# A change to a kernel

A Trainium2 kernel in raw Bass. Each change is traced through the code before it is run; then its result is given, and at the end why.

## The inputs

From the reference program:

~~~python
D_MODEL = 2048
BATCH = 1
SEQ = 256
DEPTH = 2
GRID_W = 64
CTX_LEN = 256
HEAD_DIM = 128
BLOCK = 128
ROPE_THETA = 10000.0
EPS = 1e-6
NEG_INF = -1e30
A_HEADS = 8
A_KV_HEADS = 2
A_GROUP = A_HEADS // A_KV_HEADS
WINDOW = 128
A_WIDTH = A_HEADS * HEAD_DIM
A_KV = A_KV_HEADS * HEAD_DIM
B_WIDTH = 1024
HYENA_ORDER = 2
HYENA_BANDS = 16
HYENA_EMB = 1 + 2 * HYENA_BANDS
HYENA_HID = 64
SHORT_CONV = 3
DECAY_TARGET = 1e-2
DECAY_MAX = abs(math.log(DECAY_TARGET)) / 0.3
DECAY_MIN = abs(math.log(DECAY_TARGET)) / 1.5
C_HEADS = 8
C_KV_HEADS = 2
C_GROUP = C_HEADS // C_KV_HEADS
C_WIDTH = C_HEADS * HEAD_DIM
C_KV = C_KV_HEADS * HEAD_DIM
M_HEADS = 8
Q_LORA = 512
KV_LORA = 256
NOPE_DIM = 128
ROPE_DIM = 64
V_DIM = 128
QK_DIM = NOPE_DIM + ROPE_DIM
M_WIDTH = M_HEADS * V_DIM
BRANCH = A_WIDTH + B_WIDTH
EVEN_SPLIT = (A_WIDTH, A_KV, A_KV, 3 * B_WIDTH, BRANCH)
ODD_SPLIT = (C_WIDTH, C_KV, C_KV, Q_LORA, KV_LORA, ROPE_DIM, BRANCH)
EVEN_IN = sum(EVEN_SPLIT)
~~~

The reference program's inputs, by name, type and shape:

~~~text
x: float32 [1, 256, 2048]
c: float32 [1, 2048]
ctx: float32 [1, 256, 2048]
c_ctx: float32 [2048]
ada_w: float32 [2, 2048, 6144]
ada_b: float32 [2, 6144]
norm_g: float32 [2, 2048]
w_out: float32 [2, 2048, 2048]
ev_w_in: float32 [1, 2048, 6656]
ev_qn_g: float32 [1, 128]
ev_kn_g: float32 [1, 128]
ev_sink: float32 [1, 8]
ev_conv_w: float32 [1, 3, 3072]
ev_conv_b: float32 [1, 3072]
hy_w1: float32 [1, 33, 64]
hy_b1: float32 [1, 64]
hy_f1: float32 [1, 64]
hy_w2: float32 [1, 64, 64]
hy_b2: float32 [1, 64]
hy_f2: float32 [1, 64]
hy_w3: float32 [1, 64, 4096]
hy_bias: float32 [1, 2, 1024]
od_w_in: float32 [1, 2048, 4416]
od_qn_g: float32 [1, 128]
od_kn_g: float32 [1, 128]
od_cq_g: float32 [1, 512]
od_ckv_g: float32 [1, 256]
od_wuq: float32 [1, 512, 1536]
od_wukv: float32 [1, 256, 2048]
od_mq_g: float32 [1, 192]
od_mk_g: float32 [1, 192]
~~~

## The kernel

This version passes the check below. Parts that the changes do not touch are left out, as marked.

~~~python
from contextlib import ExitStack
import numpy as np
import concourse.bass as bass
from concourse import mybir
ACT = mybir.ActivationFunctionType
ALU = mybir.AluOpType
AX = mybir.AxisListType
F32 = mybir.dt.float32
F32R = mybir.dt.float32r
P = 128
D = 2048
SEQ = 256
CTX = 256
T = SEQ + CTX
KT = D // P
# ... lines 16 to 55 left out
            "od_kr": np.ascontiguousarray(odd[:, 2304:2368].reshape(KT, P, 64).transpose(1, 0, 2)).reshape(P, KT * 64)}
def token_columns(a):
    h = np.concatenate([a["x"][0], a["ctx"][0]], axis=0)
    return {"hT": np.ascontiguousarray(h.T.reshape(KT, P, T).transpose(1, 0, 2))}
def modulation_tiles(a):
    first = a["ada_w"][0][:, :2 * D].reshape(4, 4, P, 2, 4, 512)
    first = first.transpose(4, 3, 0, 2, 1, 5)[:, ::-1]
    rest = np.stack([a["ada_w"][layer][:, 1024 * n:1024 * (n + 1)].reshape(KT, P, 1024) for layer, n in ADA_CHUNKS])
    return {"ada_first": np.ascontiguousarray(first).reshape(ADA_PIECES, P, 2048), "ada_rest": rest}
IN_TILES = ("ev_w_in", "od_w_in", "w_out", "ada_w", "x", "ctx")
IN_ROWS = ("ada_b", "norm_g", "ev_conv_w", "ev_conv_b", "ev_qn_g", "ev_kn_g", "od_qn_g", "od_kn_g", "od_cq_g",
           "od_ckv_g", "od_mq_g", "od_mk_g", "c", "c_ctx", "hy_b1", "hy_f1", "hy_b2", "hy_f2", "hy_w1", "hy_w2", "pos")
def shape_constants():
    f32 = np.float32
    c = {}
    eye = np.eye(P, dtype=f32)
    batch = np.zeros((P, 240), f32)
    batch[:, 112:128] = 1.0
    pick = np.zeros((P, 8, P), f32)
    for j in range(8):
        pick[16 * j, j, :] = 1.0
    swap128 = np.zeros((P, P), f32)
    swap64 = np.zeros((P, P), f32)
    blocks64 = np.zeros((P, P), f32)
    for m in range(P):
        swap128[(m + 64) % P, m] = 1.0
        swap64[(m // 64) * 64 + (m % 64 + 32) % 64, m] = 1.0
        blocks64[(m // 64) * 64:(m // 64) * 64 + 64, m] = 1.0
    def rope(n_rot):
        rows = SEQ // GRID_W
        row = np.repeat(np.arange(rows), GRID_W).astype(f32)
        col = np.tile(np.arange(GRID_W), rows).astype(f32)
        n_freq = n_rot // 4
        inv = (f32(THETA) ** (-np.arange(n_freq, dtype=f32) / f32(n_freq))).astype(f32)
        ang = np.concatenate([row[:, None] * inv, col[:, None] * inv], axis=-1).astype(f32)
        cos, sin = np.cos(ang).T.astype(f32), np.sin(ang).T.astype(f32)
        cc, ss = np.concatenate([cos, cos]), np.concatenate([-sin, sin])
        reps = P // n_rot
        return np.tile(cc, (reps, 1)), np.tile(ss, (reps, 1))
    ch, sh = rope(HD)
    cr, sr = rope(64)
    q = np.arange(SEQ)
    bad = np.abs(q[:, None] - q[None, :]) > 128
    mask = np.where(bad, f32(NEG_INF), f32(0)).astype(f32).reshape(2, P, SEQ).transpose(1, 0, 2).reshape(P, 2 * SEQ)
    c["core"] = np.concatenate(
        [eye, np.ones((P, P), f32), batch, np.zeros((P, 16), f32), pick.reshape(P, -1), swap128, swap64, blocks64,
         ch, sh, cr, sr, mask], axis=1).astype(f32)
    L = SEQ
    t = np.arange(L)[:, None].astype(np.float64)
    theta = np.pi * (2 * np.arange(L)[None, :] + 1) / (2 * L)
    tau = np.arange(P)[:, None].astype(np.float64) - (L - 1) / 2
    def pairs(cos, sin):
        return np.stack([cos.reshape(-1, 2, P), sin.reshape(-1, 2, P)], axis=2).reshape(-1, 4, P)
    lag = pairs(np.cos(t * theta), np.sin(t * theta)).reshape(2, P, 4 * P).transpose(1, 0, 2)
    centred = pairs(np.cos(tau * theta), np.sin(tau * theta))
    c["lag"] = np.ascontiguousarray(lag.reshape(P, 2 * 4 * P)).astype(f32)
    c["fwd"] = np.ascontiguousarray(centred.reshape(P, 4 * P)).astype(f32)
    c["inv"] = np.ascontiguousarray(centred.transpose(2, 1, 0).reshape(P, 4 * P) / L).astype(f32)
    pos = np.arange(L, dtype=f32)
    tn = pos / f32(L - 1)
    bands = np.linspace(1e-4, BANDS - 1, BANDS, dtype=f32)
    ang = (f32(2.0 * np.pi / L) * pos[:, None] * bands[None, :]).astype(f32)
    z = np.concatenate([tn[:, None], np.cos(ang), -np.sin(ang)], axis=-1).astype(f32)
    c["pos"] = np.ascontiguousarray(z.T)
    lo, hi = abs(np.log(1e-2)) / 1.5, abs(np.log(1e-2)) / 0.3
    deltas = np.linspace(hi, lo, BW, dtype=f32)
# ... lines 122 to 128 stand in the diff
    b = Plan()
    base = 16512
    at = {}
    for region, size in (("U", 65536), ("HL", 32768), ("RAW", 16384), ("EX", 8192), ("ADA", 24576), ("S", 47104), ("C", 13824),
                         ("V", 4352)):
        at[region] = base
        base += size
    assert base <= 229368
    def put(name, region, offset, shape, dt=F32):
        t = nc.alloc_sbuf_tensor_at(name, shape, dt, offset=at[region] + offset)
        return t
    K = 1024
    b.xh = put("xh", "U", 0, [P, 2, KT, 256], F32R)
    b.xl = put("xl", "U", 32 * K, [P, 2, KT, 256], F32R)
    b.wh = put("wh", "HL", 0, [P, 2, D], F32R)
    b.wl = put("wl", "HL", 16 * K, [P, 2, D], F32R)
    b.raw = put("raw", "RAW", 0, [P, 2, D])
    b.ada_acc = put("ada_acc", "ADA", 0, [P, 2, 2, 1024])
    b.ada_w = put("ada_w", "ADA", 16 * K, [P, 2, 1024])
    b.core = put("core", "C", 0, [P, 3456])
    b.cols = put("cols", "V", 0, [P, 280])
    b.ada = put("ada", "V", 1120, [P, 2, 2, 48])
    b.gain = put("gain", "V", 1888, [P, 2, KT])
    b.cond = put("cond", "V", 2016, [P, KT, 2])
    b.sink = put("sink", "V", 2144, [P, HEADS])
    b.nsink = put("nsink", "V", 2176, [P, HEADS])
    b.small = put("small", "V", 2208, [P, 4])
    b.mx = put("mx", "V", 2240, [P, 2])
    b.nb = put("nb", "V", 2272, [P, 2])
    b.rowsum = put("rowsum", "V", 2304, [P, 2])
    b.es = put("es", "V", 2336, [P, 2])
    b.den = put("den", "V", 2368, [P, 2])
    b.rden = put("rden", "V", 2400, [P, 2])
    b.condt = put("condt", "V", 2432, [P, 32])
    b.ada_part = put("ada_part", "V", 3584, [P, 2, 32])
    b.quads = put("quads", "V", 3840, [P, 32])
    b.rows = put("rows", "U", 0, [P, 3, P])
    b.mlpw = put("mlpw", "U", 2 * K, [64, 384])
    b.zpos, b.w1, b.w2 = b.mlpw[0:33, 0:256], b.mlpw[0:33, 256:320], b.mlpw[:, 320:384]
    b.mlp0 = put("mlp0", "U", 4 * K, [64, 256])
    b.mlp1 = put("mlp1", "U", 5 * K, [64, 256])
    b.mlp3 = put("mlp3", "U", 6 * K, [64, 256])
    b.w3 = [put(f"w3_{o}", "U", (8 + 16 * o) * K, [P, BW]) for o in range(2)]
    b.xsq = [put(f"xsq{h}", "U", (16 + 32 * h) * K, [P, 4, T]) for h in range(2)]
    b.decay = put("decay", "U", 40 * K, [P, 2, BW])
    b.flt = put("flt", "U", 56 * K, [P, 4, 512])
    b.kstage = put("kstage", "HL", 0, [P, 2, 4, 512])
    b.flt_s = put("flt_s", "HL", 16 * K, [P, 2, 512])
    b.flt_d = put("flt_d", "HL", 20 * K, [P, 2, 512])
    b.flt_abs = put("flt_abs", "HL", 24 * K, [P, 4, 512])
    b.hybias = put("hybias", "C", 10 * K, [1, 512])
    b.lag = put("lag", "EX", 4 * K, [P, 2, 512])
    ring = [put(f"ada_ring{i}", "ADA", 8 * i * K, [P, 2048]) for i in range(3)] + [put("ada_ring3", "C", 2 * K, [P, 2048])]
    b.ada_ring = [r[:].rearrange("p (h k n) -> p h k n", h=2, k=2) for r in ring]
    b.ada_ring.append(put("ada_ring4", "U", 12 * K, [P, 2, 4096])[:, :, 0:1024].rearrange("p h (k n) -> p h k n", k=2))
    b.condw = put("condw", "S", 32 * K, [P, KT, 32])
    b.mlp2 = put("mlp2", "S", 34 * K, [P, 256])
    b.sabs = put("sabs", "S", 36 * K, [P, 512])
    b.arow = put("arow", "S", 38 * K, [P, 2, 512])
    b.sqrow = put("sqrow", "S", 42 * K, [P, 512])
    b.tap = put("tap", "S", 44 * K, [1, 512])
    b.inv_sum = put("inv_sum", "V", 3968, [P, 2, 8])
    b.hT = put("hT", "S", 0, [P, KT, T])
    b.nsq = put("nsq", "EX", 4 * K, [P, T])
    b.nsum = put("nsum", "EX", 6 * K, [P, T])
    b.nrs = put("nrs", "V", 4032, [P, 8])
    b.nri = put("nri", "V", 4064, [P, 4])
    b.ntmp = put("ntmp", "S", 36 * K, [P, 4, T])
    b.nu = put("nu", "EX", 0, [P, 2, T])
    b.cz = put("cz", "S", 0, [P, 2, T])
    b.cx1 = put("cx1", "S", 4 * K, [P, 2, T])
    b.cx2 = put("cx2", "S", 8 * K, [P, 2, T])
    b.ztok = put("ztok", "S", 12 * K, [P, 4, 256])
    b.spec = put("spec", "S", 16 * K, [P, 4, 2, 256])
    b.prod = put("prod", "S", 24 * K, [P, 2, 512])
    b.kf = put("kf", "S", 28 * K, [P, 2, 4, 256])
    b.fwd = put("fwd", "S", 36 * K, [P, 4, P])
    b.inv = put("inv", "S", 38 * K, [P, 4, P])
    b.fold = put("fold", "S", 40 * K, [P, 2, 2, 2, P])
    b.odd = put("odd", "S", 44 * K, [P, 2, 2, P])
    b.sq = put("sq", "S", 0, [P, 2, T])
    b.qk = [put(f"qk{kv}", "S", (4 + 10 * kv) * K, [P, 5, T]) for kv in range(KV)]
    b.rq = put("rq", "V", 2560, [P, GROUP, 4])
    b.qscale = put("qscale", "V", 2624, [P, KV, GROUP * 4])
    b.nqscale = put("nqscale", "V", 2752, [P, KV, GROUP * 4])
    b.vtok = put("vtok", "S", 24 * K, [P, 2, 4, HD])
    b.sgate = put("sgate", "S", 28 * K, [P, 4, T])
    b.prob = put("prob", "S", 36 * K, [P, 2, T])
    b.probT = put("probT", "S", 40 * K, [P, 4, 256])
    b.ost = put("ost", "S", 44 * K, [P, 2, 256])
    b.th = put("th", "EX", 0, [P, 2, T])
    b.hout = put("hout", "EX", 0, [P, 2, T])
    b.rs = put("rs", "EX", 4 * K, [P, T])
    b.vpre = put("vpre", "EX", 6 * K, [P, T])
# ... lines 223 to 229 stand in the diff
    b.ckv = put("ckv", "S", 0, [P, 2, T])
    b.kgqa = put("kgqa", "S", 4 * K, [P, KV, T])
    b.krpre = put("krpre", "S", 8 * K, [P, T])
    b.vpre1 = put("vpre1", "S", 10 * K, [P, KV, T])
    b.vmla = put("vmla", "S", 16 * K, [P, 4, 1024])
    b.qr = put("qr", "S", 32 * K, [P, 4, 256])
    b.kr = put("kr", "S", 36 * K, [P, T])
    b.qrx = put("qrx", "S", 38 * K, [P, 4, P])
    b.prob1 = put("prob1", "S", 40 * K, [P, 2, T])
    b.rs1 = put("rs1", "S", 44 * K, [P, T])
    b.silu = put("silu", "S", 44 * K, [P, 2, 256])
    b.silu0 = put("silu0", "U", 60 * K, [P, 2, 256])
    b.qo = put("qo", "ADA", 0, [P, 16, 256])
    b.ckvh = put("ckvh", "ADA", 16 * K, [P, 2, T], F32R)
    b.ckvl = put("ckvl", "ADA", 20 * K, [P, 2, T], F32R)
    b.probT1 = put("probT1", "EX", 0, [P, 4, 256])
    b.sq1 = put("sq1", "EX", 4 * K, [P, 2, T])
    b.rope1 = put("rope1", "V", 2560, [P, 256])
    b.vgqa = put("vgqa", "U", 16 * K, [P, KV, 4, HD])
    b.cq = put("cq", "U", 20 * K, [P, 4, 256])
    b.cqh = put("cqh", "U", 24 * K, [P, 4, 256], F32R)
    b.cql = put("cql", "U", 28 * K, [P, 4, 256], F32R)
    at_col = 0
    views = {}
    for name, width in (("ident", P), ("ones", P), ("batch", 256), ("pick", 8 * P), ("swap128", P), ("swap64", P),
                    ("blocks64", P), ("ch", 256), ("sh", 256), ("cr", 256), ("sr", 256), ("mask", 512)):
        views[name] = b.core[:, at_col:at_col + width]
        at_col += width
    b.ident, b.ones, b.batch = views["ident"], views["ones"], views["batch"]
    b.pick = views["pick"].rearrange("p (j m) -> p j m", j=8)
    b.swap128, b.swap64, b.blocks64 = views["swap128"], views["swap64"], views["blocks64"]
    b.ch, b.sh, b.cr, b.sr = views["ch"], views["sh"], views["cr"], views["sr"]
    b.mask = views["mask"].rearrange("p (q k) -> p q k", q=2)
    return b
COL = {"ada_b": 0, "norm_g": 96, "conv_w": 128, "conv_b": 200, "ev_qn": 224, "ev_kn": 225, "od_qn": 226,
       "od_kn": 227, "cq": 228, "ckv": 232, "mq_n": 234, "mk_n": 235, "mq_r": 236, "mk_r": 237, "c": 238,
       "c_ctx": 254, "b1": 270, "f1": 271, "b2": 272, "f2": 273, "ev_qn_sw": 274, "ev_kn_sw": 275, "od_qn_sw": 276,
       "od_kn_sw": 277}
ADA_PIECES = 32
ADA_RING = 5
ADA_GROUPS = 8
ADA_GROUP_STORES = 12
ADA_CHUNKS = [(0, 4), (0, 5)] + [(1, n) for n in range(6)]
def ada_both(chunk):
    layer, n = ADA_CHUNKS[chunk]
    return layer == 0 or n < 4
def ada_piece(nc, dve, b, s, p):
    chunk, k = p // KT, p % KT
    acc = b.ada_acc[:, chunk % 2]
    w = b.ada_w[:, p % 2, :]
    dve.wait_ge(s.ada_landed[p % 2], 16 * (p // 2 + 1))
    both = ada_both(chunk)
    if k == 0:
        if chunk >= 2:
            dve.wait_ge(s.ada_folded, ada_folds(chunk - 2))
        ins = nc.vector.tensor_scalar(acc[:, 0, :], w, b.cond[:, k, 0:1], None, ALU.mult)
    else:
        dve.wait_ge(s.ada_lat, p if both else sum(16 for c in range(chunk) if ada_both(c)))
        if not both:
            dve.wait_ge(s.ada_used, p)
        ins = nc.vector.scalar_tensor_tensor(out=acc[:, 0, :], in0=w, scalar=b.cond[:, k, 0:1], in1=acc[:, 0, :],
                                             op0=ALU.mult, op1=ALU.add)
    if not both:
        ins.then_inc(s.ada_used, 1)
        if k == KT - 1:
            ada_fold(nc, dve, b, s, chunk)
# ... lines 296 to 348 left out
def filter_stage(tick):
    for f, first in enumerate(FILTER_TICK):
# ... lines 351 to 363 left out
def start_block(nc, blk, b, s, ps, g):
# ... lines 365 to 407 left out
    def _(pe):
# ... lines 409 to 434 left out
        def filters(f, stage):
            o, c = f // 2, f % 2
            if stage == 0:
# ... lines 438 to 441 left out
                for n, i in enumerate((0, 2, 1, 3)):
# ... lines 443 to 505 left out
        for n, (i, k) in enumerate(PAIR_REST):
# ... lines 507 to 583 left out
    def _(dve):
# ... lines 585 to 650 left out
        def modulation(grp):
            j, shifts = divmod(grp, 2)
            dve.wait_ge(s.ada_summed, grp + 1)
            at = 4 * j if shifts else KT + 4 * j
            turned = ps[6].rearrange("p (i q w) -> p w i q", i=4, q=4)[:, 0:2]
            chain(v.tensor_reduce(b.ada[:, 0, :, at:at + 4], turned, AX.X, ALU.add))
            v.tensor_tensor(b.ada[:, 0, :, at:at + 4], b.ada[:, 0, :, at:at + 4],
                            b.cols[:, at:at + 4].unsqueeze(1).to_broadcast([P, 2, 4]), ALU.add).then_inc(s.ada_stored, 1)
            if not shifts:
                dve.wait_ge(s.ada_stored, 3 * j + 1)
                gains = b.cols[:, COL["norm_g"] + 4 * j:COL["norm_g"] + 4 * j + 4]
                v.scalar_tensor_tensor(out=b.gain[:, :, 4 * j:4 * j + 4], in0=b.ada[:, 0, :, at:at + 4], scalar=1.0,
                                       in1=gains.unsqueeze(1).to_broadcast([P, 2, 4]), op0=ALU.add,
                                       op1=ALU.mult).then_inc(s.ada_stored, 1)
        def split(j):
            for k in range(4 * j, 4 * j + 4):
# ... lines 667 to 671 left out
                v.tensor_copy(b.xh[:, :, k, :], u).then_inc(s.norm_high, 1)
                dve.wait_ge(s.norm_high, k + 1)
                v.tensor_tensor(b.xl[:, :, k, :], u, b.xh[:, :, k, :].bitcast(F32), ALU.subtract).then_inc(s.norm_low, 1)
# ... lines 675 to 707 left out
def norm_block(nc, blk, b, s, ps, g, t):
# ... lines 709 to 715 left out
    def _(pool):
        for k in range(KT):
            pool.wait_ge(s.norm_shifted, 2 * KT + 2 * (k + 1))
            nc.gpsimd.tensor_copy(b.xh[:, :, k, :], b.nu[:, k % 2, :].rearrange("p (v t) -> p v t", v=2)).then_inc(
# ... lines 720 to 765 left out
    def _(dve):
# ... lines 767 to 775 left out
        for k in range(KT + 2):
# ... lines 777 to 780 left out
            if k >= 2:
                j = k - 2
                dve.wait_ge(s.norm_high, KT + j + 1)
                v.tensor_tensor(b.xl[:, :, j, :], b.nu[:, j % 2, :].rearrange("p (v t) -> p v t", v=2),
                                b.xh[:, :, j, :].bitcast(F32), ALU.subtract).then_inc(s.norm_low, 1)
# ... lines 786 to 812 left out
def pair_product(nc, pe, b, s, t, i, k, bank, high, low):
# ... lines 814 to 817 left out
    nc.tensor.matmul(out, wh[:, k, :], b.xh[:, :, k, :], start=(k == 0), stop=False)
    nc.tensor.matmul(out, wl[:, k, :], b.xh[:, :, k, :], start=False, stop=False)
    pe.wait_ge(s.norm_low, low)
    return nc.tensor.matmul(out, wh[:, k, :], b.xl[:, :, k, :], start=False, stop=(k == KT - 1))
def product(nc, pe, b, s, t, bank, first=0, count=2, ready=None):
# ... lines 823 to 827 left out
    if ready is not None:
        pe.wait_ge(s.lo_done, t + 1)
        for k in range(KT):
            pe.wait_ge(ready[0], k + 1)
            nc.tensor.matmul(out, wh[:, k, :], b.xh[:, seg, k, :], start=(k == 0), stop=False)
            nc.tensor.matmul(out, wl[:, k, :], b.xh[:, seg, k, :], start=False, stop=False)
            pe.wait_ge(ready[1], k + 1)
            last = nc.tensor.matmul(out, wh[:, k, :], b.xl[:, seg, k, :], start=False, stop=(k == KT - 1))
        last.then_inc(s.proj_done, 1)
        return
    for k in range(KT):
        nc.tensor.matmul(out, wh[:, k, :], b.xh[:, seg, k, :], start=(k == 0), stop=False)
        nc.tensor.matmul(out, wh[:, k, :], b.xl[:, seg, k, :], start=False, stop=False)
    pe.wait_ge(s.lo_done, t + 1)
    for k in range(KT):
        last = nc.tensor.matmul(out, wl[:, k, :], b.xh[:, seg, k, :], start=False, stop=(k == KT - 1))
# ... lines 844 to 850 left out
def ada_pieces(i):
    return (ADA_L0 + 2 * i, ADA_L0 + 2 * i + 1) if i < L0_TILES - 1 else ()
def l0_tile(i):
    if i < A0:
        g, r = divmod(i, 6)
        return "conv", (3584, 1536, 2560)[r // 2] + 256 * g + P * (r % 2)
    if i < GB:
        kv, r = divmod(i - A0, 10)
        if r == 0:
            return "norm", 1024 + P * kv
        if r == 1:
            return "v", 1280 + P * kv
        if r < 6:
            return "norm", P * (4 * kv + r - 2)
        return "gate", 4608 + P * (4 * kv + r - 6)
    return "gate", 4608 + 1024 + P * (i - GB)
def l0_weights(g, i):
    col = l0_tile(i)[1]
    return g.ev_tiles[col // P].rearrange("p (k n) -> p k n", k=KT)
def out_weights(g, layer, i):
    return g.out_tiles[layer, i].rearrange("p (k n) -> p k n", k=KT)
def l0_drains(i):
    kinds = [l0_tile(j)[0] for j in range(i + 1)]
    by_act = sum(k in ("norm", "v") for k in kinds)
    return by_act, len(kinds) - by_act
def layer0_block(nc, blk, b, s, banks, ps, g):
    t0 = 0
    view2 = lambda ap: ap.rearrange("p (v t) -> p v t", t=256)
    view2v = lambda ap: ap.rearrange("p (v t) -> p v t", t=P)
    @blk.sync
    def _(sp):
        sp.wait_ge(s.ada_summed, ADA_GROUPS)
        sp.wait_ge(s.norm_shifted, 2 * KT)
        sp.dma_start(b.fwd[:], g.fwd.rearrange("p (a c) -> p a c", a=4)).then_inc(s.core_in, 16)
        sp.dma_start(b.inv[:], g.inv.rearrange("p (a c) -> p a c", a=4)).then_inc(s.core_in, 16)
        sp.dma_start(b.core[:, 4 * P:3456], g.core[:, 4 * P:3456]).then_inc(s.core_in, 16)
        for i in range(L0_TILES):
            if i >= 4:
                load_raw(sp, b, s, i, l0_weights(g, i), (KT, P))
            if i == 0 or (i < A0 and i > 2 and i % 6 == 2):
                grp = i // 6
                if grp > 0:
                    sp.wait_ge(s.spec_mul, 16 * grp)
                for o in range(2):
                    sp.dma_start(b.kf[:, o], g.kf_d[o, grp // 2, :, :, 256 * (grp % 2):256 * (grp % 2) + 256]).then_inc(
                        s.kf_in, 16)
            if i - 4 >= 3 and (i - 4) % 6 == 3 and (i - 4) // 6 <= GROUPS:
                grp = (i - 4) // 6 - 1
                if 0 <= grp < GROUPS:
                    for c in range(2):
                        sp.wait_ge(s.mixed, 4 * grp + 3 + c)
                        sp.dma_start(g.oraw_d[2 * grp + c], b.hout[:, c, :]).then_inc(s.oraw_out, 16)
            u = attention_unit(i - 4)
            if u is not None:
                store_unit(sp, b, s, g, u)
            if i >= GB + 2:
                store_gated(sp, b, s, g, i - 2 - GB)
            if i in (GB - 2, GB - 1):
                load_mixed(sp, b, s, g, i - GB + 2)
            if GB + 2 <= i < GB + 8:
                load_mixed(sp, b, s, g, i - GB)
        load_raw(sp, b, s, L0_TILES, out_weights(g, 0, 0), (KT, P))
        for i in range(L0_TILES, L0_TILES + 4):
            u = attention_unit(i - 4)
            if u is not None:
                store_unit(sp, b, s, g, u)
# ... lines 917 to 923 stand in the diff
        pool.wait_ge(s.ada_pe_used, ADA_PIECES)
        for i in range(L0_TILES):
            for p in ada_pieces(i):
                ada_load(pool, b, s, g.ada_rest, p)
            z = hyena_job(i, 1, 4)
            if z is not None:
                grp = z // 2
                if z % 2 == 0:
                    pool.wait_ge(s.drained_dve, l0_drains(6 * grp + 1)[1])
                else:
                    pool.wait_ge(s.mixed, 4 * grp + 2)
                if z > 0:
                    pool.wait_ge(s.zT, z)
                whole = b.cz[:].rearrange("p c (v t) -> p (c v) t", v=2)
                for r in range(2):
                    nc.gpsimd.tensor_tensor(b.fold[:, :, :, r, :].rearrange("p c v t -> p (c v) t"),
                                            whole[:, :, 0:P], whole[:, :, 255:P - 1:-1],
                                            (ALU.add, ALU.subtract)[r]).then_inc(s.folded, 1)
            f = hyena_job(i, 3, 0)
            if f is not None:
                for j in range(4):
                    pool.wait_ge(s.spec_mul, 8 * f + 2 * (j + 1))
                    nc.gpsimd.tensor_tensor(
                        b.spec[:, j], b.spec[:, j], b.prod[:, j % 2, :].rearrange("p (v c) -> p v c", v=2),
                        ALU.subtract if j % 2 == 0 else ALU.add).then_inc(s.spec_add, 1)
    @blk.tensor
    def _(pe):
        def transposes(z):
            pe.wait_ge(s.folded, 2 * (z + 1))
            if z >= 1:
                pe.wait_ge(s.spec_mul, 8 * z)
            for c in range(2):
                for t in range(4):
                    last = nc.tensor.transpose(ps[4 + c][:, t * P:(t + 1) * P], b.fold[:, c, t // 2, t % 2, :], b.ident)
            last.then_inc(s.zT, 1)
        def forward(f):
            pe.wait_ge(s.ztok_ready, 2 * (f + 1))
            if f == 0:
                pe.wait_ge(s.core_in, 80)
            else:
                pe.wait_ge(s.mixed, 2 * f)
            z = b.ztok[:].rearrange("p (v h) c -> p v h c", h=2)
            for q in range(4):
                nc.tensor.matmul(view2(ps[2 + q]), b.fwd[:, q, :], z[:, :, q % 2, :], start=True, stop=True).then_inc(
                    s.spectrum, 1)
        def inverse(f):
            pe.wait_ge(s.spec_add, 4 * (f + 1))
            for c in range(2):
                if f > 0:
                    pe.wait_ge(s.mixed, 2 * f)
                for odd in range(2):
                    for v in range(2):
                        for pair in range(2):
                            q = 2 * pair + odd
                            last = nc.tensor.matmul(ps[(6, 2)[c]][:, 256 * odd + P * v:256 * odd + P * v + P],
                                                    b.spec[:, q, v, c * P:(c + 1) * P], b.inv[:, q, :],
                                                    start=(pair == 0), stop=(pair == 1))
                last.then_inc(s.inverted, 1)
        def sum_squares(kv, j):
            n = 5 * kv + j
            pe.wait_ge(s.drained_act, l0_drains(A0 + 10 * kv + (j + 1 if j else 0))[0])
            if j == 0:
                pe.wait_ge(s.ada_stored, ADA_GROUP_STORES + 3 + kv)
                if kv:
                    pe.wait_ge(s.rs_step, 2)
                nc.tensor.matmul(ps[7], b.ones, b.sq[:, n % 2, :], start=True, stop=True).then_inc(s.ssq_mm, 1)
# ... lines 990 to 1009 left out
        def scores(u):
# ... lines 1011 to 1018 left out
            for q in range(2):
                at = 256 * part + P * q
                lhs = b.qk[kv][:, 1 + head, at:at + P]
# ... lines 1022 to 1094 left out
    def _(act):
# ... lines 1096 to 1155 left out
        def exps(u):
# ... lines 1157 to 1163 left out
            for q in range(2):
                at = 4 * (n // 2) + 2 * (n % 2) + q
                a.activation(b.prob[:, q, 0:keys], ps[2 + q][:, 0:keys], ACT.Exp, bias=b.nb[:, q:q + 1],
                             scale=b.qscale[:, kv, at:at + 1], accum_out=b.rowsum[:, q:q + 1]).then_inc(s.exped, 1)
# ... lines 1168 to 1207 left out
    def _(dve):
# ... lines 1209 to 1241 left out
        def spectra(f):
# ... lines 1243 to 1249 left out
            for pair, (kc, ks) in enumerate(((0, 1), (2, 3))):
# ... lines 1251 to 1317 left out
        def softmax(u):
# ... lines 1319 to 1326 left out
            for q in range(2):
                at = 4 * (n // 2) + 2 * (n % 2) + q
                v.tensor_scalar(b.nb[:, q:q + 1], b.mx[:, q:q + 1], b.nqscale[:, kv, at:at + 1],
# ... lines 1330 to 1342 left out
            if i > 0:
                split_low(nc, dve, b, s, t0 + i + 1)
            if i in ADA_SLOTS:
                ada_store(nc, dve, b, s, ps[7], ADA_SLOTS.index(i))
            drain(i)
            if hyena_job(i, 3, 0) is not None:
                spectra(hyena_job(i, 3, 0))
            if hyena_job(i, 4, 1) is not None:
                mix(hyena_job(i, 4, 1))
            kv, r = divmod(i - A0, 10)
            if 0 <= kv < KV and r in (0, 2, 3, 4, 5):
                rope(kv, r - 1 if r else 0)
            if 0 <= kv < KV and r == 3:
                scale_key(kv)
            if 0 <= kv < KV and r == 7:
                query_scales(kv)
            if attention_unit(i - 2) is not None:
                output(attention_unit(i - 2))
            if attention_unit(i) is not None:
                softmax(attention_unit(i))
            if i >= GB:
                m = i - GB
                dve.wait_ge(s.drained_dve, l0_drains(i)[1])
                dve.wait_ge(s.back_in[m % 2], 16 * (m // 2 + 1))
                v.scalar_tensor_tensor(out=b.ofin[:, m % 2, :], in0=b.ofin[:, m % 2, :], scalar=0.5,
                                       in1=b.oback[:, m % 2, :], op0=ALU.mult, op1=ALU.mult).then_inc(
                                           s.gated_ready, 1)
            for p in ada_pieces(i) if i > 1 else (*ada_pieces(0), *ada_pieces(1)) if i else ():
                ada_piece(nc, dve, b, s, p)
def hyena_job(i, first, second):
    grp, r = divmod(i, 6)
    if r == first and grp < GROUPS:
        return 2 * grp
    if second > first and r == second and grp < GROUPS:
        return 2 * grp + 1
    if second < first and r == second and 1 <= grp <= GROUPS:
        return 2 * grp - 1
    return None
def attention_unit(i):
    kv, r = divmod(i - A0 - 8, 10)
    if 0 <= kv < KV and r < 8:
        return 8 * kv + r
    return None
def gate_index(i):
    return i - GB + 8 if i >= GB else 4 * ((i - A0) // 10) + (i - A0) % 10 - 6
def gate_slot(n):
    return GB + n - 8 if n >= 8 else A0 + 10 * (n // 4) + 6 + n % 4
def store_unit(sp, b, s, g, u):
    kv, n = divmod(u, 8)
    part = n % 2
    sp.wait_ge(s.o_ready, u + 1)
    sp.dma_start(g.o_d[4 * kv + n // 2][:, 256 * part:256 * part + 256], b.ost[:, u % 2, :]).then_inc(
        s.o_out[u % 2], 16)
def load_mixed(sp, b, s, g, m):
    if m == 0:
        sp.wait_ge(s.oraw_out, 16 * 8)
        sp.wait_ge(s.scored, 8)
    if m >= 2:
        sp.wait_ge(s.gated_ready, m - 1)
    sp.dma_start(b.oback[:, m % 2, :], g.oraw_d[m]).then_inc(s.back_in[m % 2], 16)
def store_gated(sp, b, s, g, m):
    sp.wait_ge(s.gated_ready, m + 1)
    sp.dma_start(g.o_d[8 + m], b.ofin[:, m % 2, :]).then_inc(s.gated_out[m % 2], 16)
def load_o(sp, b, s, g, k):
    if k < HEADS:
        for part in range(2):
# ... lines 1409 to 1415 stand in the diff
def out_pieces(i):
    return range(ADA_OUT + 2 * max(i - 1, 0), min(ADA_OUT + 2 * i, KT * len(ADA_CHUNKS)))
def out_block(nc, blk, b, s, banks, ps, g, layer, t0):
    segs = 2 - layer
    width = 256 * segs
    done = lambda count: 2 * KT * layer + count
    @blk.sync
    def _(sp):
        def h_load(j):
            if j >= 2:
                sp.wait_ge(s.out_added, done(segs * (j - 1)))
            sp.dma_start(b.hres[:, j % 2, 0:width], (g.hT, g.hres_d)[layer][:, j, 0:width]).then_inc(
                s.out_res_in[j % 2], 16)
        def out_store(grp):
            sp.wait_ge(s.out_copied, 2 * (grp + 1))
# ... lines 1431 to 1438 stand in the diff
                load_o(sp, b, s, g, k)
        for i in range(OUT_TILES):
            if i >= 2:
                load_raw(sp, b, s, t0 + i, out_weights(g, layer, i), (KT, P))
            if i >= 1:
                h_load(i - 1)
            if layer == 1 and i >= 7 and i % 4 == 3:
                out_store(i // 4 - 1)
        if layer == 0:
            for i in range(2):
                load_raw(sp, b, s, t0 + OUT_TILES + i, l1_weights(g, i)[0], (KT, P))
        h_load(OUT_TILES - 1)
        if layer == 1:
            out_store(3)
            for r in range(2):
                sp.wait_ge(s.out_tok_out[r], 32)
    if layer == 0:
        @blk.gpsimd
        def _(pool):
            for i in range(OUT_TILES):
                for p in out_pieces(i):
                    ada_load(pool, b, s, g.ada_rest, p)
                if i > 0:
                    sum_squares(nc, pool, b, s, i - 1, s.out_added, 2 * i)
    @blk.tensor
    def _(pe):
        def to_tokens(j):
            grp = j // 4
            pe.wait_ge(s.out_added, done(j + 1))
            if j % 4 == 0 and grp >= 2:
                pe.wait_ge(s.out_copied, 2 * (grp - 1))
            for r in range(2):
                last = nc.tensor.transpose(ps[2 + 2 * (grp % 2) + r][:, P * (j % 4):P * (j % 4) + P],
                                           b.hT[:, j, P * r:P * r + P], b.ident)
            last.then_inc(s.out_turned, 1)
        for i in range(OUT_TILES):
            if layer == 0 and i in (7, 15):
                ada_columns(nc, pe, b, s, ps[7], 6 + i // 8)
            if i >= 2:
                pe.wait_ge(s.out_added, done(segs * (i - 1)))
            elif layer:
                pe.wait_ge(s.odd_drained, len(FILLS))
            product(nc, pe, b, s, t0 + i, ps[i % 2], first=layer, count=segs,
                    ready=((s.out_o_high, s.odd_o_high)[layer], (s.out_o_low, s.odd_o_low)[layer]) if i == 0 else None)
            if layer == 1 and i >= 1:
                to_tokens(i - 1)
        if layer == 1:
            to_tokens(OUT_TILES - 1)
    @blk.scalar
    def _(act):
        def copy_out(grp):
            act.wait_ge(s.out_turned, 4 * (grp + 1))
            if grp >= 2:
                act.wait_ge(s.out_tok_out[grp % 2], 16)
            for r in range(2):
                nc.scalar.activation(b.otok[:, grp % 2, r, :], ps[2 + 2 * (grp % 2) + r], ACT.Copy).then_inc(
                    s.out_copied, 1)
# ... lines 1496 to 1502 stand in the diff
                split_high(nc, act, b, s, t0 + i + 1)
            if layer == 1 and i >= 4 and i % 4 == 0:
                copy_out(i // 4 - 1)
        if layer == 1:
            copy_out(3)
    @blk.vector
    def _(dve):
# ... lines 1510 to 1516 stand in the diff
                split_low(nc, dve, b, s, t0 + i + 1)
            if layer == 0 and i in (7, 15):
                ada_store(nc, dve, b, s, ps[7], 6 + i // 8)
            dve.wait_ge(s.proj_done, t0 + i + 1)
            dve.wait_ge(s.out_res_in[i % 2], 16 * (i // 2 + 1 + KT // 2 * layer))
            for v in range(segs):
                cols = slice(256 * v, 256 * v + 256)
                nc.vector.scalar_tensor_tensor(out=b.hT[:, i, cols], in0=ps[i % 2][:, cols],
                                               scalar=b.ada[:, layer, v, 32 + i:33 + i], in1=b.hres[:, i % 2, cols],
                                               op0=ALU.mult, op1=ALU.add).then_inc(s.out_added, 1)
            if layer == 0:
                for p in out_pieces(i):
                    ada_piece(nc, dve, b, s, p)
L1_TILES = 41
T1 = OUT0 + OUT_TILES
MLA0 = 19
NORMED = ("ckv", "kr", "k", "q", "cq", "kn", "qn", "qr")
PICK_LAG = 6
ROTATED = ("kr", "k", "q", "qr")
GROUPED = {"ckv": 2, "cq": 4, "kn": 4}
MEAN = {"ckv": 256, "cq": 512, "kr": 64, "qr": 64}
def l1_slot(i):
    if i < 2:
        return [("ckv", i, T)]
    if i == 2:
        return [("kr", 0, T)]
    if i < 5:
        return [("k", i - 3, T)]
    if i < 7:
        return [("v", i - 5, T)]
    if i < 15:
        return [("q", i - 7, 256)]
    if i < 19:
        return [("cq", i - 15, 256)]
    if i < MLA0 + 12 and (i - MLA0) % 2 == 0:
        half, r = divmod((i - MLA0) // 2, 3)
        if r == 0:
            return [("kn", 4 * half + n, T) for n in range(4)] + [("vm", 4 * half + n, T) for n in range(4)]
        pair = 2 * half + r - 1
        return [("qn", 2 * pair, 256), ("qn", 2 * pair + 1, 256), ("qr", pair, 256)]
    return [("gate", l1_gate(i), 256)]
def l1_gate(i):
    if i >= MLA0 + 12:
        return i - MLA0 - 6 if i < L1_TILES else None
    return (i - MLA0) // 2 if i > MLA0 and (i - MLA0) % 2 else None
FILLS = [f for i in range(L1_TILES) for f in l1_slot(i)]
FIRST_FILL = [sum(len(l1_slot(j)) for j in range(i)) for i in range(L1_TILES + 1)]
def fill_is(m, kinds):
    return 0 <= m < len(FILLS) and FILLS[m][0] in kinds
def count_fills(m, kinds):
    return sum(f[0] in kinds for f in FILLS[:max(m + 1, 0)])
def closes_norm(m):
    if not fill_is(m, NORMED):
        return False
    return (FILLS[m][1] + 1) % GROUPED.get(FILLS[m][0], 1) == 0
def count_norms(m):
    return sum(closes_norm(j) for j in range(m + 1))
def swap_step(m):
    return m + (1 if FILLS[m][0] == "qr" else 2)
def group_end(m):
    return fill_is(m, ("kn",)) and FILLS[m][1] % 4 == 3
def hurried(m):
    return FILLS[m][:2] == ("q", HEADS - 1)
def rotated_at(step):
    return [m for m in range(len(FILLS)) if fill_is(m, ROTATED) and swap_step(m) == step]
def swaps_before(step):
# ... lines 1583 to 1617 left out
def layer1_block(nc, blk, b, s, banks, ps, g, t0):
# ... lines 1619 to 1632 left out
    def _(pe):
        def fill(i, m):
# ... lines 1635 to 1642 left out
            if kind in ("kn", "vm"):
# ... lines 1644 to 1646 left out
                for c, (wp, xp) in enumerate(((0, b.ckvh), (0, b.ckvl), (1, b.ckvh))):
# ... lines 1648 to 1655 left out
            elif kind in ("qn", "qr"):
# ... lines 1657 to 1659 left out
                for c, (wp, xp) in enumerate(((0, b.cqh), (0, b.cql), (1, b.cqh))):
# ... lines 1661 to 1774 left out
    def _(act):
# ... lines 1776 to 1839 left out
        def gated_high(n):
            act.wait_ge(s.odd_silu, n + 1)
            a.activation(b.xh[:, 1, n, :], b.qo[:, n, :], ACT.Copy).then_inc(s.odd_o_high, 1)
# ... lines 1843 to 1886 left out
    def _(dve):
# ... lines 1888 to 1944 left out
        def gated_low(n):
            dve.wait_ge(s.odd_o_high, n + 1)
            v.tensor_tensor(b.xl[:, 1, n, :], b.qo[:, n, :], b.xh[:, 1, n, :].bitcast(F32), ALU.subtract).then_inc(
# ... lines 1948 to 1981 left out
def semaphores(nc, ctx):
    s = Plan()
    def sem(name):
        return ctx.enter_context(nc.semaphore(name))
# ... lines 1986 to 2014 left out
    s.flt_mm = sem("flt_mm")
    s.flt_sd = sem("flt_sd")
    s.flt_sum = sem("flt_sum")
    s.flt_used = sem("flt_used")
    s.gated_out = [sem(f"gated_out{i}") for i in range(2)]
    s.gated_ready = sem("gated_ready")
    s.row_kept = sem("row_kept")
    s.h_out = sem("h_out")
    s.hi_done = sem("hi_done")
    s.inverted = sem("inverted")
    s.joined = sem("joined")
    s.k_mm = sem("k_mm")
    s.k_out = sem("k_out")
    s.k_scaled = sem("k_scaled")
    s.kept = sem("kept")
    s.kf_in = sem("kf_in")
    s.lo_done = sem("lo_done")
    s.mixed = sem("mixed")
    s.mlp_arg = sem("mlp_arg")
    s.mlp_mm = sem("mlp_mm")
    s.mx_ready = sem("mx_ready")
    s.nb_ready = sem("nb_ready")
    s.norm_high = sem("norm_high")
    s.norm_low = sem("norm_low")
    s.norm_root = sem("norm_root")
    s.norm_rstd = sem("norm_rstd")
    s.norm_scaled = sem("norm_scaled")
    s.norm_spread = sem("norm_spread")
    s.norm_shifted = sem("norm_shifted")
    s.norm_summed = sem("norm_summed")
    s.normed = sem("normed")
    s.o_out = [sem(f"o_out{i}") for i in range(2)]
    s.o_ready = sem("o_ready")
    s.odd_cos = sem("odd_cos")
    s.odd_drained = sem("odd_drained")
    s.odd_exped = sem("odd_exped")
    s.odd_filled = sem("odd_filled")
    s.odd_kept = sem("odd_kept")
    s.odd_kept_half = sem("odd_kept_half")
    s.odd_kr = sem("odd_kr")
    s.odd_mx = sem("odd_mx")
    s.odd_nb = sem("odd_nb")
    s.odd_normed = sem("odd_normed")
    s.odd_o_high = sem("odd_o_high")
    s.odd_o_low = sem("odd_o_low")
    s.odd_out = sem("odd_out")
    s.odd_pick = sem("odd_pick")
    s.odd_prob = sem("odd_prob")
    s.odd_probT = sem("odd_probT")
    s.odd_pv = sem("odd_pv")
    s.odd_rden = sem("odd_rden")
    s.odd_root = sem("odd_root")
    s.odd_roped = sem("odd_roped")
    s.odd_rstd = sem("odd_rstd")
    s.odd_scored = sem("odd_scored")
    s.odd_silu = sem("odd_silu")
    s.odd_sums = sem("odd_sums")
    s.odd_swap = sem("odd_swap")
    s.odd_swap_used = sem("odd_swap_used")
    s.odd_tanhed = sem("odd_tanhed")
    s.odd_turned = sem("odd_turned")
    s.odd_twice = sem("odd_twice")
    s.odd_vT = sem("odd_vT")
    s.odd_vtok = sem("odd_vtok")
    s.odd_crossed = sem("odd_crossed")
    s.oraw_out = sem("oraw_out")
# ... lines 2081 to 2087 stand in the diff
    s.out_turned = sem("out_turned")
    s.pair_in = [sem(f"pair_in{i}") for i in range(2)]
    s.probT_mm = sem("probT_mm")
    s.probT_ready = sem("probT_ready")
    s.prob_ready = sem("prob_ready")
    s.proj_done = sem("proj_done")
    s.pv_mm = sem("pv_mm")
    s.raw_landed = [sem(f"raw_landed{i}") for i in range(2)]
    s.rden_ready = sem("rden_ready")
    s.rope_cos = sem("rope_cos")
    s.rope_sin = sem("rope_sin")
    s.roped = sem("roped")
    s.rotated_in = [sem(f"rotated_in{i}") for i in range(4)]
    s.rows_in = sem("rows_in")
    s.rs_ready = sem("rs_ready")
    s.rs_step = sem("rs_step")
    s.scored = sem("scored")
    s.spec_add = sem("spec_add")
    s.spec_mul = sem("spec_mul")
    s.spectrum = sem("spectrum")
    s.squared = sem("squared")
    s.squares_summed = sem("squares_summed")
    s.ssq_mm = sem("ssq_mm")
    s.tanhed = sem("tanhed")
    s.vT = sem("vT")
    s.vtok_ready = sem("vtok_ready")
    s.x_squared = sem("x_squared")
    s.x_summed = sem("x_summed")
    s.x_in = sem("x_in")
    s.zT = sem("zT")
    s.ztok_ready = sem("ztok_ready")
    return s
def dram_tensors(nc, aps, out):
    g = Plan()
    g.ada_first = aps["ada_first"]
    g.ada_rest = aps["ada_rest"]
    g.core = aps["core"]
    g.decay = aps["decay"]
    g.ev_sink = aps["ev_sink"]
    g.ev_tiles = aps["ev_tiles"]
    g.fwd = aps["fwd"]
    g.hy_bias = aps["hy_bias"]
    g.hy_w3 = aps["hy_w3"]
    g.inv = aps["inv"]
    g.lag = aps["lag"]
    g.mlpw = aps["mlpw"]
    g.od_kr = aps["od_kr"]
    g.od_tiles = aps["od_tiles"]
    g.out_tiles = aps["out_tiles"]
    g.od_wukv = aps["od_wukv"]
    g.od_wuq = aps["od_wuq"]
    g.rows = aps["rows"]
    g.hT = aps["hT"]
    g.out = out
    g.kf_d = nc.dram_tensor("spectra", (2, 2, P, 4, 512), F32, kind="Internal").ap()
    g.hres_d = nc.dram_tensor("residual", (P, KT, T), F32, kind="Internal").ap()
    g.oraw_d = nc.dram_tensor("mixed", (8, P, T), F32, kind="Internal").ap()
    g.o_d = nc.dram_tensor("gated", (KT, P, T), F32, kind="Internal").ap()
    return g
def hybrid_backbone(nc, g):
    b = sbuf_map(nc)
    with ExitStack() as ctx:
        banks = ctx.enter_context(nc.psum_tensor("banks", [P, 8, 512], F32))
        ps = [banks[:, i, :] for i in range(8)]
        s = semaphores(nc, ctx)
        blk = ctx.enter_context(nc.Block())
# ... lines 2154 to 2185 left out
~~~

## The check

Each version is built for the chip and then run in the instruction-level simulator with its race detector on. The run must end, and the outputs must be finite and agree with the reference within bounds. A version can fail by a data race, a semaphore race, a deadlock, NaN or inf, wrong values, a read of memory that it has not written, or a refusal by the build. The simulator fills memory that was never written with NaN and refuses most reads of bytes that still belong to an earlier tile. The race detector takes semaphore waits and drains, with what follows from them, as order. Queue order serves between TensorE's matmuls and transposes, except in the row-tile case below; on another engine it does not order a compute instruction's write after an earlier compute instruction's read, whatever the distance. It also counts as data races, when nothing orders them, two engines on one PSUM bank and 32-partition quadrant, reads included; two matmuls from different row tiles of one tiling mode into one bank and quadrant; and two Pool instructions in which different Q7 cores both read or both write the same 16 partitions, the cores being counted from each operand's start partition. A wait on an engine's compute instruction covers its earlier compute instructions. Most reads of SBUF or PSUM bytes last written under another tensor's name are refused, padding included.

## Change 1, to the kernel above

~~~diff
--- before.py
+++ after.py
@@ -122,7 +122,7 @@
     dec = np.exp(-tn[:, None] * deltas[None, :]).astype(f32)
     c["decay"] = np.ascontiguousarray(dec.reshape(2, P, BW).transpose(1, 0, 2).reshape(P, 2 * BW))
     return c
-ORING = 6
+ORING = 7
 class Plan:
     pass
 def sbuf_map(nc):
@@ -223,7 +223,7 @@
     b.qsw = put("qsw", "EX", 6 * K, [P, 2, 256])
     b.oback = put("oback", "S", 4 * K, [P, 2, T])
     b.ofin = put("ofin", "S", 8 * K, [P, 2, T])
-    b.orow = put("orow", "S", 28 * K, [P, ORING, T])
+    b.orow = [put(f"orow{n}", "S", at * K, [P, T]) for n, at in enumerate((28, 30, 32, 34, 12, 36, 38))]
     b.otok = put("otok", "S", 32 * K, [P, 2, 2, 512])
     b.hres = put("hres", "EX", 0, [P, 2, T])
     b.kn = put("kn", "S", 0, [P, HEADS, T])
@@ -917,7 +917,7 @@
             if i < L0_TILES + 2:
                 store_gated(sp, b, s, g, i - 2 - GB)
             if i == L0_TILES:
-                for k in range(3):
+                for k in range(5):
                     load_o(sp, b, s, g, k)
     @blk.gpsimd
     def _(pool):
@@ -1409,7 +1409,7 @@
             sp.wait_ge(s.o_out[part], 16 * (k + 1))
     else:
         sp.wait_ge(s.gated_out[k % 2], 16 * ((k - HEADS) // 2 + 1))
-    sp.dma_start(b.orow[:, k % ORING, :], g.o_d[k]).then_inc(s.out_o_in[k % ORING], 16)
+    sp.dma_start(b.orow[k % ORING][:], g.o_d[k]).then_inc(s.out_o_in[k % ORING], 16)
 OUT_TILES = KT
 ADA_OUT = ADA_L0 + 2 * (L0_TILES - 1)
 OUT0 = L0_TILES
@@ -1431,8 +1431,8 @@
             sp.dma_start(g.out[0, :, 512 * grp:512 * grp + 512].rearrange("(r p) n -> p r n", p=P),
                          b.otok[:, grp % 2]).then_inc(s.out_tok_out[grp % 2], 16)
         if layer == 0:
-            for k in range(3, KT):
-                if k == ORING:
+            for k in range(5, KT):
+                if k == 10:
                     load_raw(sp, b, s, t0 + 1, out_weights(g, 0, 1), (KT, P))
                 if k >= ORING:
                     sp.wait_ge(s.out_o_low, k - ORING + 1)
@@ -1496,7 +1496,7 @@
         if layer == 0:
             for k in range(KT):
                 act.wait_ge(s.out_o_in[k % ORING], 16 * (k // ORING + 1))
-                nc.scalar.activation(b.xh[:, :, k, :], b.orow[:, k % ORING, :].rearrange("p (v t) -> p v t", v=2),
+                nc.scalar.activation(b.xh[:, :, k, :], b.orow[k % ORING][:].rearrange("p (v t) -> p v t", v=2),
                                      ACT.Copy).then_inc(s.out_o_high, 1)
         for i in range(OUT_TILES):
             if i + 1 < OUT_TILES or layer == 0:
@@ -1510,7 +1510,7 @@
         if layer == 0:
             for k in range(KT):
                 dve.wait_ge(s.out_o_high, k + 1)
-                nc.vector.tensor_tensor(b.xl[:, :, k, :], b.orow[:, k % ORING, :].rearrange("p (v t) -> p v t", v=2),
+                nc.vector.tensor_tensor(b.xl[:, :, k, :], b.orow[k % ORING][:].rearrange("p (v t) -> p v t", v=2),
                                         b.xh[:, :, k, :].bitcast(F32), ALU.subtract).then_inc(s.out_o_low, 1)
         for i in range(OUT_TILES):
             if i + 1 < OUT_TILES or layer == 0:
@@ -2081,7 +2081,7 @@
     s.out_added = sem("out_added")
     s.out_copied = sem("out_copied")
     s.out_o_high = sem("out_o_high")
-    s.out_o_in = [sem(f"out_o_in{i}") for i in range(6)]
+    s.out_o_in = [sem(f"out_o_in{i}") for i in range(ORING)]
     s.out_o_low = sem("out_o_low")
     s.out_res_in = [sem(f"out_res_in{i}") for i in range(2)]
     s.out_tok_out = [sem(f"out_tok_out{i}") for i in range(2)]
~~~

### Trace

1. The hunks, in the diff's order:
   - `ORING` goes from 6 to 7.
   - `b.orow` changes from one tensor at S+28K to seven [P, T] tensors at S+28, 30, 32, 34, 12, 36 and 38 K.
   - The layer 0 tail on the sync queue issues `load_o` for k = 0..4 at `i == L0_TILES`, where it issued k = 0..2.
   - `load_o` targets `b.orow[k % ORING][:]` and increments `s.out_o_in[k % ORING]`.
   - `out_block` starts its loads at k = 5 and moves one `load_raw` from k = 6 to k = 10.
   - The ACT and DVE readers in `out_block` use the list.
   - `s.out_o_in` has `ORING` semaphores.

2. Shapes and space. A slot is 512 fp32 = 2048 bytes per partition. The highest slot ends at S+40K, inside the 46K region, and every slot starts at a multiple of 2K. No region grows. `b.orow[k % ORING][:].rearrange("p (v t) -> p v t", v=2)` gives [P, 2, 256], the shape of `b.xh[:, :, k, :]`. ACT and DVE read it from SBUF as before. One semaphore is added; the full list is partly left out, but the Trainium skill's 256 on the core, of which some are reserved, is above the printed names. This closes.

3. Ring counts.
   - k = 0: slot 0, the readers wait 16.
   - k = 7: slot 0 again. Sync first waits `out_o_low >= 1`, so DVE has finished k = 0. ACT's read of k = 0 is covered, because DVE waited `out_o_high >= 1` first.
   - k = 15: slot 1 after k = 1 and 8. The reader waits 16 * (15 // 7 + 1) = 48, which matches three loads.
   - Each reuse follows consumption of the slot, so no two DMAs on one semaphore are in flight together.

   The semaphore counts agree.

4. Does the later `load_raw` block? At k = 10 it precedes `out_o_low >= 4`. The loads for k = 0..9 are already issued, so ACT and DVE can reach k = 3 without it. Tile `t0 + 1` is split only after the ACT and DVE loops over k. The body of `load_raw` is left out, but the move only delays it behind loads that do not depend on it. For k = 9 the waits are `out_o_low >= 3` and `gated_out[1] >= 16`, both reachable. No cycle appears.

5. Slot 4 at S+12K..14K. Who used these bytes?
   - `ztok` covers 12..16K and belongs to the convolution part.
   - `qk[0]` covers 4..14K, so row 4, head 3 of kv 0, lies here. Its late readers are the scores of units 0..7. `load_mixed` with m = 0 is earlier on the sync queue and waits `scored >= 8`, so those reads are over.
   - `ofin` ends at 12K, so it does not touch the slot.
   - Afterwards `b.hT[:, 6, cols]` is written here in `out_block`. DVE's last orow read in slot 4 is k = 11. The write to `hT` row 6 waits `proj_done`, and tile 0's product waits `ready[1]` up to 16, that is `out_o_low >= 16`.

   Slot 4 is ordered on both sides.

6. Slot 3 at S+34K..36K. `b.sgate` is at 28K with shape [P, 4, T], so it covers 28..36K and row 3 occupies exactly 34..36K. Previously k = 3 went to the same bytes but was issued from `out_block`. Now it is issued at `i == L0_TILES`. Is sgate row 3 dead by then?

7. The tile numbers. `l0_tile` gives six tiles for each of four conv groups, so A0 = 24; two attention blocks of ten give GB = 44. `gate_slot(15)` = GB + 7 = 51, so L0_TILES = 52. `attention_unit(i)` uses i - 32:
   - `output(attention_unit(i - 2))` on DVE runs unit 14 at i = 50 and unit 15 at i = 51.
   - `store_unit` for `attention_unit(i - 4)` stores unit 14 at i = 52 and unit 15 at i = 53.

   Unit 15 has n = 7, head 7 // 2 = 3 and part 1, so its gate is row 3 of kv 1. By `gate_index`, that is gate 7, drained at i = 43.

8. Does `output` read `sgate`? Its body is left out. The schedule fits only that use. Gates 4..7 arrive at i = 40..43 in a buffer of four rows, while units 6 and 7 of kv 0 are output at i = 40 and 41; row 3 is rewritten at 43, after unit 7. `store_unit` then sends `b.ost` to `g.o_d`, named "gated", with no later multiplication by a gate, so the gate has to be applied by the time `ost` is written. No other printed buffer holds the head gates.

9. Sync waits ahead of the new load, at i = 52:
   - `store_unit(14)`: `o_ready >= 15`, so output of unit 14 is done, not unit 15.
   - `store_gated` with m = 52 - 2 - 44 = 6: `gated_ready >= 7`. The seventh increment belongs to m = 6, at the end of DVE iteration i = 50. Output 15 is in iteration 51.
   - `load_o(3)`: `o_out[part] >= 16 * 4`, which means units 6 and 7 are stored.
   - `load_o(4)` waits for 16 * 5, units 8 and 9, and comes later anyway.
   - `load_raw` for tile 52 was issued earlier; its body is left out, but reuse of the raw buffer last used by tile 50 asks only that this tile has been split. `split_low` of tile 50 is called in DVE iteration 49.

   The first printed wait that covers output 15 is `o_ready >= 16` in `store_unit(15)`, at i = 53, after the five loads.

10. The old count of three fits this. Slots 0..2 are sgate rows 0..2, whose last users are units 9, 11 and 13, covered by `o_ready >= 15`. Row 3 was left for `out_block`, whose loads follow the wait for unit 15. The new count takes k = 3 across that border. The DMA writes 34..36K while DVE iteration 51 may still have to read row 3 for unit 15.

11. Remaining slots. Slots 5 and 6 at 36..40K lie on `prob`, and are loaded from `out_block` after `o_ready >= 16`; unit 15's output needs its probabilities consumed, so those bytes are free. Slots 0 and 1 also share bytes with `hT` rows 14 and 15, written only after `proj_done`, as for slot 4.

12. Ranking. The ring arithmetic, slot 4 and the moved weight load hold. The load of k = 3 into S+34K has no ordering with the read of `sgate` row 3 by the output of unit 15. Wrong values for head 7 are a possible result if the DMA lands first, but the missing order is there on every schedule and the race detector meets it first. The forecast is a data race in SBUF; what stays open is that the body of `output` is not printed.

Verdict before the run: it fails with a data race (chance of passing: 10 in 100).

### Result

The version failed with a data race.

~~~text
RaceCondition: Single-core race (core 0)
READ(sgate_127) without proper synchronization with prior op WRITE(orow3_141) that updates out_o_in3 to 16, but this READ only waited on out_o_in3 >= 0. The prior op is SDMA packets on HWDGE queue of SP (qSPDynamicHW) engines 0,1,2,3,4,5,6,7,8,9,10,11,12,13,14,15 (#142 on engine 0).
Prior Instruction I-1622 :  SP DMACopy wait:S[o_out1]>=64 out=[dt.float32@orow3_141_set:[[512, 128], [1, 512]]] in=[dt.float32@gated_set+196608:[[512, 128], [1, 512]]] queue=qSPDynamicHW mode=Copy oob_is_err=True cce_op=AluOpType.bypass single_packet=False ant_dge_precooked=True  update:S[out_o_in3]+=16
Current Instruction I-7210 : DVE TensorScalarPtr wait:S[o_out1]>=112 out=[dt.float32@ost_130_set+256:[[512, 128], [1, 256]]] in=[dt.float32@banks_set+3072:[[4096, 128], [1, 256]], 0.5, dt.float32@sgate_127_set+1792:[[2048, 128], [1, 256]]] op0=AluOpType.mult reverse0=False op1=AluOpType.mult reverse1=False apply_transpose=False is_tensor_scalar_addr=False is_scalar_tensor_tensor=True is_tensor_tensor_scan=False negate_second_output=False  update:S[o_ready]++1
~~~

## Trying a fix

Step 10 found it: `orow3_141`, loaded at `o_out1` >= 64, meets the DVE read of `sgate_127` at element 1792, row 3, for unit 15. Slot 3 needs bytes dead by unit 14's output: S+16K, `qk[1]` row 1, last scored by units 8 and 9, keeps all five early loads.

~~~diff
--- before.py
+++ after.py
@@ -224,5 +224,5 @@
     b.oback = put("oback", "S", 4 * K, [P, 2, T])
     b.ofin = put("ofin", "S", 8 * K, [P, 2, T])
-    b.orow = [put(f"orow{n}", "S", at * K, [P, T]) for n, at in enumerate((28, 30, 32, 34, 12, 36, 38))]
+    b.orow = [put(f"orow{n}", "S", at * K, [P, T]) for n, at in enumerate((28, 30, 32, 16, 12, 36, 38))]
     b.otok = put("otok", "S", 32 * K, [P, 2, 2, 512])
     b.hres = put("hres", "EX", 0, [P, 2, T])
~~~

Slot 3 leaves `sgate` and takes S+16K..18K. The earlier `o_ready >= 15` wait likely covers the scores of units 8 and 9 through the left-out output chain. `hT` row 8 is written there only after `proj_done`, hence after `out_o_low` reaches 16. Counts, ring depth and early loads stay. The remaining risk is an unprinted reader of `qk[1]` row 1 or a fault in slot 4 that the first one hid; a pass is expected. Chance of passing: 87 in 100.

The patched version passed the check.

The pass confirms that slot 3 at S+16K is free when `load_o(3)` is issued, in the simulator only, as the patched version was not run on a chip. The patch cures the fault: the seven slots, the five early loads and every wait stay, so no overlap is given up. That the wait for unit 14 covers the scores of units 8 and 9 was a guess at left-out lines, and the pass agrees with it.

## Why change 1 failed

The deciding rule, from the check, is that two overlapping accesses on different queues, at least one of them a write, need an order made by semaphore waits or drains; a place in the issue order is not one.

The unchanged lines were safe because k = 3 was issued in `out_block`, after `store_unit` of unit 15 had waited `o_ready` >= 16.

A chip could be harmed too: the Trainium skill's architecture overview calls unsynced concurrent access to one memory a real hazard, and the last unit's gate could become gated data (not run).

The trace in hindsight. Steps 9 and 10 decided it, and they hold: the waits ahead of `load_o(3)` stop short of unit 15.

The tile numbers of step 7 recount: A0 = 24, GB = 44, L0_TILES = 52, unit 15 output at i = 51 and stored at i = 53.

Step 8 inferred that `output` reads `sgate`, its body being left out; the message settles that, since its DVE instruction multiplies PSUM by `sgate` into `ost`. Steps 4 and 9 rest partly on the unseen `load_raw`, and step 5 on how `scored` is counted. The message settles step 9, and the patched version bears out the other two: it keeps the `load_raw` at k = 10 and still loads 12K at `i == L0_TILES`. No second fault showed.

To carry over. When a prefetch into a reused buffer is issued earlier, take each newly early slot's bytes, find the last reader or writer under the old name, and check that a wait already passed on the issuing queue covers that access, not only the one before it.
